# A change to a kernel

A Trainium2 kernel in raw Bass. Each change is traced through the code before it is run; then its result is given, and at the end why.

## The inputs

From the reference program:

~~~python
D_MODEL = 2048
BATCH = 1
SEQ = 256
DEPTH = 1
EPS = 1e-6
HEAD_DIM = 128
GLA_HEADS = 4
GLA_DK = 64
GLA_DV = 128
GLA_GATE_RANK = 16
GLA_TAU = 16.0
GLA_CHUNK = 64
DIL_HEADS = 12
DIL_PATTERNS = ((128, 1), (512, 4), (2048, 16))
ROPE_THETA = 500000.0
ROPE_DIM = HEAD_DIM // 4
MASK_VALUE = -1e30
PEER_HEADS = 8
PEER_NKEYS = 128
PEER_NEXPERTS = PEER_NKEYS * PEER_NKEYS
PEER_QDIM = 256
PEER_TOPK = 16
PEER_TOKEN_BLOCK = 128
GLA_QK_W = GLA_HEADS * GLA_DK
GLA_V_W = GLA_HEADS * GLA_DV
DIL_W = DIL_HEADS * HEAD_DIM
MIX_W = GLA_V_W + DIL_W
IN_SPLITS = (GLA_QK_W, GLA_QK_W, GLA_V_W, GLA_GATE_RANK, GLA_GATE_RANK, GLA_V_W, DIL_W, DIL_W, DIL_W)
IN_W = sum(IN_SPLITS)
DEPTH_2 = 2
EXPAND = 2
D_INNER = EXPAND * D_MODEL
PLE_DIM = 256
N_MIXERS = 2
POOL_WINDOWS = (2, 4, 8, 16)
N_POOL_GROUPS = len(POOL_WINDOWS)
POOL_GROUP_DIM = D_INNER // N_POOL_GROUPS
LRU_HEADS = 16
LRU_BLOCK = D_INNER // LRU_HEADS
CONV_WIDTH = 4
LRU_C = 8.0
RMS_EPS = 1e-6
def setup_inputs(seed=0):
    out = dict(first_inputs(seed))
    for name, value in second_inputs(seed + 1).items():
        if name != "x":
            out[name + "_2"] = value
    return out
def setup_inputs(seed=0):
    import zlib
    import numpy as np
    out = dict(_drawn_inputs(seed))
    spreads = {}
    factors = {'gla_bias_f': 3.072,
     'gla_bias_b': 2.828,
     'gla_out_g': 10.739,
     'q_norm_g': 6.163,
     'k_norm_g': 5.665,
     'conv_b_2': 3.192,
     'lru_ba_2': 61.381,
     'lru_bx_2': 36.427,
     'g_ple_in_2': 15.799,
     'norm2_g': 9.599,
     'g_post_2': 3.086,
     'pool_b_2': 3.018,
     'pool_scale_2': 4.132,
     'g_ple_out_2': 3.058}
    for name, (base, spread) in spreads.items():
        noise = np.random.default_rng([zlib.crc32(name.encode()), seed]).standard_normal(out[name].shape)
        drawn = base * np.exp(spread * noise) if base else spread * noise
        out[name] = jnp.asarray(drawn.astype(out[name].dtype))
    for name, factor in factors.items():
        out[name] = (out[name] * factor).astype(out[name].dtype)
    return out
~~~

## The kernel

This version passes the check below. Parts that the changes do not touch are left out, as marked.

~~~python
# ... lines 1 to 3 stand in the diff
FR = mybir.dt.float32r
U32 = mybir.dt.uint32
ALU = mybir.AluOpType
ACT = mybir.ActivationFunctionType
AX = mybir.AxisListType
T = 256
D = 2048
KD = 16
NRAW = 3
# ... lines 13 to 19 left out
VECS = [
    ("norm1_g", 16), ("norm2_g", 16), ("gla_bias", 4), ("gla_out_g", 4), ("q_norm_g", 1), ("k_norm_g", 1),
    ("g_pre_2", 32), ("g_post_2", 32), ("g_ple_in_2", 32), ("g_ple_out_2", 32),
    ("pool_b_2", 32), ("pool_scale_2", 32), ("conv_w_2", 128), ("conv_b_2", 32),
# ... lines 24 to 41 left out
C_L = [C_U1 + 56]
C_O = [C_L[0] + 80]
C_E = [C_O[0] + 32]
C_G = [C_E[0] + 2]
C_L.append(C_G[0] + 16)
C_O.append(C_L[1] + 72)
# ... lines 48 to 53 stand in the diff
    def __init__(self, sem, names):
        self.sem, self.names, self.k = sem, list(names), 0
        self.value = {n: i + 1 for i, n in enumerate(self.names)}
        assert len(self.value) == len(self.names)
    def one(self, name):
        assert self.names[self.k] == name, (name, self.names[self.k])
        self.k += 1
        return 1
    def at(self, name):
        return self.value[name]
def build(nc, d, out):
    place = {"at": 640}
    def put(name, shape, dt=F32):
        size = 4
        for x in shape[1:]:
            size *= x
        t = nc.alloc_sbuf_tensor_at(name, shape, dt, offset=place["at"])
        place["at"] += (size + 31) // 32 * 32
        assert place["at"] <= 229368, (name, place["at"])
        return t
    def sem(name):
        return nc.alloc_semaphore(name)
# ... lines 76 to 89 left out
    TMP = put("TMP", [128, 2, T])
    SP8 = put("SP8", [128, 3, 32])
    stream()
    base = place["at"]
# ... lines 94 to 105 left out
    QKV = put("QKV", [128, 3, 3, T])
# ... lines 107 to 136 left out
    ES = SP8[:, 0, 0:16]
    OA = put("OA", [128, 2, NB, 128])
    OB = put("OB", [128, 2, NB, 128])
    place["at"] = peer
    stream()
    CO = put("CO", [128, NC, 2, T], FR)
    place["at"] = base
    P = put("P", [128, 2, 2, T], FR)
    PT = put("PT", [128, 2, T])
    Y = put("Y", [128, 32, 2, T], FR)
    late = place["at"]
# ... lines 148 to 151 left out
    place["at"] = late
    UCS = put("UCS", [128, 2, 4, T])
    ZBS = put("ZBS", [128, 2, 4, T])
    RG = put("RG", [128, 4, T])
# ... lines 156 to 163 stand in the diff
    QY = GA[:, 40:56, :]
    SK = GA[:, 32:40, :].rearrange("p n t -> p (n t)").rearrange("p (c k) -> p c k", c=16)
    SC = GA[:, 56:72, :].rearrange("p n t -> p (n t)").rearrange("p (a c k) -> p a c k", a=2, c=16)
    BB, LS, E1, E2 = (XT[:, 4 * i:4 * i + 4, :] for i in range(4))
# ... lines 168 to 174 left out
    SM = TMP[:, :, :].rearrange("p s (a c) -> p s a c", a=2)
    SB = {0: SB0, 2: GA[:, 56:72, :], 4: OO, 6: EE, 8: OO}
    def vec(name, i=0, p0=0, p1=128):
        o = VOFF[name] + i
        return VEC[p0:p1, o:o + 1]
    order = []
    win = d["w_in"]
    for i in [8] + list(range(8)) + list(range(9, 13)):
        order.append(win[i])
    for h in range(12):
        for j in range(3):
            order.append(win[13 + 12 * j + h])
    order += [d["w_out"][i] for i in range(16)]
    order += [d["w_query"][i] for i in range(16)]
# ... lines 189 to 193 left out
    order += down_part(0) + up_part(0) + down_part(1) + up_part(1)
    w2 = d["w_in_2"]
    for g in range(4):
        order += [w2[8 * g + i] for i in range(8)]
        for hf in range(2):
            order += [w2[32 + 8 * g + 4 * hf + i] for i in range(4)]
            order += [d["pool_w"][4 * g + 2 * hf + i] for i in range(2)]
    for l in range(2):
        if l == 1:
            for g in range(8):
# ... lines 204 to 211 stand in the diff
    s_vec = sem("vec_landed")
    s_xt = [sem(f"xt_landed{i}") for i in range(4)]
    s_const = {n: sem(n + "_landed") for n in ("ones", "ident", "bias", "gmask", "rope", "rot", "scan", "gla_up",
                                              "iota", "sub_keys", "inv")}
# ... lines 216 to 224 left out
    s_used = sem("chunk_used")
    s_ah, s_al = sem("a_high_made"), sem("a_low_made")
    s_sq = sem("square_made")
# ... lines 228 to 234 left out
    s_zsig, s_zm = sem("z_sigmoid_made"), sem("z_multiplied")
    s_gsig, s_gm = sem("gate_sigmoid_made"), sem("gate_multiplied")
    s_om, s_eg, s_em = sem("o_scaled"), sem("e_times_gain"), sem("e_scaled")
    s_ev, s_eva = sem("evacuated_dve"), sem("evacuated_act")
    bank, need, EV, EVA = {}, {}, {}, {}
    held = {}
    def plan(key, b, by, value):
        bank[key], need[key] = b, held.get(b)
        held[b] = (by, value)
# ... lines 244 to 250 left out
    def plan_dve(key, b):
        nonlocal n_ev
        n_ev += 1
        EV[key] = n_ev
        plan(key, b, s_ev, n_ev)
    for c in range(C_GLA, C_WO):
        plan_dve(c, 5 if c == C_GLA + 3 else c % 3)
    for c in range(C_WO, C_D0):
        plan_dve(c, c % 4)
    for p in range(2):
        for c in range(C_DOWN[p], C_DOWN[p] + PARTS[p][1]):
            plan_dve(c, c % 4)
        for q in range(8):
            n_ev += 1
            EV["up", p, q] = n_ev
            plan(("up", p, q), up_bank(p, q), s_ev, n_ev)
    for l in range(2):
        k = 0
        for c in range(C_L[l], C_O[l]):
            x = (c - C_L[l]) % (9 if l else 20)
            if l == 0 and x in (12, 13, 18, 19):
                for o in range(2):
                    plan_dve((c, o), k % 4)
                    k += 1
# ... lines 275 to 289 stand in the diff
    a_free = {1: C_WO, 2: C_U1, 3: C_O[0], 4: C_L[1], 5: C_O[1]}
    PIECES = [(0, 2), (2, 4), (4, 8), (8, 12), (12, 16)]
    LAST_PIECES = [(0, 4), (4, 8), (8, 12), (12, 14), (14, 16)]
    def two(names):
# ... lines 294 to 296 left out
    ad_n = two(("nq", "nk", "r1", "r2", "r3", "sm", "mx", "rc", "m0", "m1", "hi", "lo"))
    AP = [Steps(sem(f"att_pe{w}"), ap_n[w]) for w in range(2)]
    AA = [Steps(sem(f"att_act{w}"), aa_n[w]) for w in range(2)]
    AD = [Steps(sem(f"att_dve{w}"), ad_n[w]) for w in range(2)]
    GP = Steps(sem("gla_pe"), ["up", "vt0", "vt1", "kt0", "kt1"] + [(x, k) for k in range(3) for x in ("sp", "st")]
               + [(x, h) for h in range(4) for x in ("sc0", "sc1", "o", "ss")])
    GS = Steps(sem("gla_act"), ["abs", "exp", "ln", "E1", "E2", "DC", "vn0", "vn1", "kn0", "kn1"]
               + [(x, h) for h in range(4) for x in ("er", "ot", "sq", "ln", "rs")])
    GL = Steps(sem("gla_dve"), ["z", "ls0", "ls", "scan", "bl", "rv", "bb", "ks"]
# ... lines 306 to 309 left out
    TP = Steps(sem("topk_pe"), [("sc", q, a) for q in range(4) for a in range(2)] + [("tr", a) for a in range(2)])
    TS = Steps(sem("topk_act"), [("sc", q, a) for q in range(4) for a in range(2)]
               + [x for a in range(2) for x in (("ex", a), ("ix", a, 0), ("ix", a, 1), ("ix", a, 2))])
    TD = Steps(sem("topk_dve"), [(s, a, hc) for q in range(4) for a in range(2) for hc in range(4 * q, 4 * q + 4)
# ... lines 314 to 339 left out
            coef_used[n_coef[p, i]] = C_UP[p] + i + 1
    L0 = Steps(sem("pool_dve"), ["up0"]
               + [x for g in range(4) for x in
                  [y for i in range(8) for y in [("s", g, i, k) for k in range(g + 1)]
# ... lines 344 to 355 stand in the diff
            e.dma_start(XT[:, 4 * i:4 * i + 4, :], x4[:, 4 * i:4 * i + 4, :]).then_inc(s_xt[i], 16)
        p2 = d["p_2"].rearrange("p (l k t) -> p l k t", l=2, k=2)
        piece(0)
        for c in range(NCH):
            if c >= NRAW:
                e.wait_ge(s_lo, c - NRAW + 1)
            e.dma_start(RAW[:, c % NRAW, :], order[c]).then_inc(s_raw[c % NRAW], 16)
# ... lines 363 to 399 left out
    def summed(e, m):
# ... lines 401 to 404 left out
        if m == 2:
            e.wait_ge(s_ev, EV["up", 1, 0])
# ... lines 407 to 433 left out
    def gla_pe(e, s):
        if s == 0:
            e.wait_ge(s_r, 2)
            e.wait_ge(s_ev, EV[C_GLA])
# ... lines 438 to 442 left out
        if s in (7, 8):
            src, nm = ((GV, "vt"), (KS, "kt"))[s - 7]
            if s == 7:
                e.wait_ge(s_const["ident"], 16)
                e.wait_ge(GL.sem, GL.at("z"))
                e.wait_ge(s_ev, EV[C_GLA + 8])
            else:
                e.wait_ge(GL.sem, GL.at(("ks", 3)))
            for hf in range(2):
                if s == 8:
                    e.wait_ge(GS.sem, GS.at(f"vn{hf}"))
# ... lines 454 to 457 left out
                ins.then_inc(GP.sem, GP.one(f"{nm}{hf}"))
# ... lines 459 to 543 left out
                e.wait_ge(AD[1 - w].sem, AD[1 - w].at(("lo", h - 1)))
# ... lines 545 to 585 left out
    def pe_out(e):
        n = 0
        for i in range(3):
            e.wait_ge(s_lo, C_WO + i + 1)
            wait_bank(e, C_WO + i)
            if i == 0:
                e.wait_ge(GS.sem, GS.at(("rs", 3)))
                e.wait_ge(GL.sem, GL.at(("lo", 3)))
            for k in range(12):
                if k >= 4 and i == 0:
                    e.wait_ge(AD[k % 2].sem, AD[k % 2].at(("lo", k - 4)))
# ... lines 597 to 612 left out
        for i in range(3):
            for k in range(12, 16):
                if i == 0:
                    e.wait_ge(AD[k % 2].sem, AD[k % 2].at(("lo", k - 4)))
# ... lines 617 to 630 left out
    def topk_pe(e, q, a):
        if q == 0 and a == 0:
            e.wait_ge(s_const["sub_keys"], 16)
        e.wait_ge(s_ev, EV[C_Q + 4 * q + 3])
# ... lines 635 to 641 left out
        ins.then_inc(TP.sem, TP.one(("sc", q, a)))
    def topk_index_pe(e, a):
        e.wait_ge(TD.sem, TD.at(("g2", a)))
        e.wait_ge(TS.sem, TS.at(("ix", 0, 2) if a else ("sc", 3, 1)))
# ... lines 646 to 690 left out
    def pe_pool(e):
        c0 = C_L[0]
        entering(e, 2, 2, c0)
        for g in range(4):
            for x in range(20):
                c = c0 + 20 * g + x
                if x in (12, 13, 18, 19):
                    e.wait_ge(L0.sem, L0.at(("lo", g, 7)))
# ... lines 699 to 706 left out
                        pass
    def wait_y(e, l, k):
        if l == 0:
            e.wait_ge(L0.sem, L0.at(("ly", k // 8, k % 8)))
# ... lines 711 to 729 stand in the diff
                e.wait_ge(s_lo, c + 1)
                for b in range(16):
                    ins = block(e, psum(("o", l, i)), c, b, Y, 16 * hf + b, hf == b == 0, hf == 1 and b == 15)
                ins.then_inc(s_used, 1)
# ... lines 734 to 749 left out
        c0, m = C_G[l], 5 + 4 * l
# ... lines 751 to 755 left out
    def pe_lru(e):
        c0 = C_L[1]
        entering(e, 6, 4, c0)
        for g in range(8):
            for x in range(9):
                c = c0 + 9 * g + x
                if x == 8:
# ... lines 763 to 765 left out
                    else:
                        e.wait_ge(RA.sem, RA.at(("ig", g - 1)))
                    for hh in range(2):
                        for ax in range(2):
                            for o in range(2):
                                for k in range(2):
                                    if ax == o == 0:
                                        e.wait_ge(L1.sem, L1.at(("lo", g, 2 * hh + k)))
# ... lines 774 to 780 left out
        e.wait_ge(RA.sem, RA.at(("ig", 6)))
# ... lines 782 to 795 left out
    def hi(e, c):
# ... lines 797 to 799 left out
        e.activation(WH[:, c % NSPL, :], RAW[:, c % NRAW, :], ACT.Copy).then_inc(s_hi, 1)
    def hi_to(e, c):
        while at_hi["n"] <= min(c, NCH - 1):
            hi(e, at_hi["n"])
            at_hi["n"] += 1
    def square(e, m, k, src):
# ... lines 806 to 811 left out
        e.activation(dst, src, ACT.Square).then_inc(s_sq, 1)
    def a_high(e, N, k, gain):
        if k == 0 and N:
            e.wait_ge(s_used, a_free[N])
        e.activation(A[:, k, 0, :], XT[:, k, :], ACT.Copy, scale=gain).then_inc(s_ah, 1)
    def norm(e, m):
# ... lines 818 to 823 left out
        e.activation(R[:, :], BANK[4][:, 0:T], ACT.Ln, bias=vec("eps"), scale=1.0 / D).then_inc(s_r, 1)
        e.wait_ge(s_r, 2 * m + 1)
        e.activation(R[:, :], R[:, :], ACT.Exp, scale=-0.5).then_inc(s_r, 1)
    def gla_act(e, s):
        if s == 1:
# ... lines 829 to 831 left out
            e.activation(E1[:, :, :], LS[:, :, :], ACT.Exp, scale=-1.0).then_inc(GS.sem, GS.one("exp"))
            e.wait_ge(GS.sem, GS.at("exp"))
            e.activation(E2[:, :, :], E1[:, :, :], ACT.Ln, bias=vec("one")).then_inc(GS.sem, GS.one("ln"))
        if s == 4:
            e.wait_ge(GL.sem, GL.at("bb"))
            e.activation(E1[:, :, :], BB[:, :, :], ACT.Exp).then_inc(GS.sem, GS.one("E1"))
            e.activation(E2[:, :, :], BB[:, :, :], ACT.Exp, scale=-1.0).then_inc(GS.sem, GS.one("E2"))
            e.activation(DC[:, :, :], BL[:, :, :], ACT.Exp).then_inc(GS.sem, GS.one("DC"))
        if s in (7, 8):
            dst, nm, pn = ((VN, "vn", "vt"), (KN, "kn", "kt"))[s - 7]
            for hf in range(2):
                e.wait_ge(GP.sem, GP.at(f"{pn}{hf}"))
                e.activation(dst[:, 2 * hf:2 * hf + 2, :, :],
                             BANK[3 + hf][:, :].rearrange("p (m s c) -> p m s c", m=2, s=2),
                             ACT.Copy).then_inc(GS.sem, GS.one(f"{nm}{hf}"))
        if 12 <= s < 28:
            h, w = (s - 12) // 4, (s - 12) % 4
            if w == 0:
                if h == 0:
                    e.wait_ge(GP.sem, GP.at("kt1"))
                e.activation(KS[:, h, :], GR[:, h, :], ACT.Exp, scale=-1.0).then_inc(GS.sem, GS.one(("er", h)))
            if w == 1:
                e.wait_ge(GP.sem, GP.at(("o", h)))
                e.activation(GV[:, h, :], BANK[4][:, 0:T], ACT.Copy).then_inc(GS.sem, GS.one(("ot", h)))
                e.activation(BB[:, h, :], BANK[4][:, 0:T], ACT.Square).then_inc(GS.sem, GS.one(("sq", h)))
# ... lines 857 to 863 left out
            e.wait_ge(GL.sem, GL.at(("lo", 3)))
# ... lines 865 to 883 left out
            e.wait_ge(AD[w].sem, AD[w].at(("mx", h)))
# ... lines 885 to 933 left out
    def act_out(e):
# ... lines 935 to 940 left out
        for n in range(16):
            hi_to(e, C_WO + n + (3 if n < 3 else 2))
            e.wait_ge(s_ev, EV[C_WO + n])
# ... lines 944 to 955 left out
    def topk_scores(e, q, a):
        e.wait_ge(TP.sem, TP.at(("sc", q, a)))
        e.activation(SC[:, a, 4 * q:4 * q + 4, :], BANK[5 + a][:, :].rearrange("p (c k) -> p c k", c=4),
                     ACT.Copy).then_inc(TS.sem, TS.one(("sc", q, a)))
    def gates_out(e, q):
# ... lines 961 to 966 left out
        e.activation(ST[:, s, :, w * NB:w * NB + NB].rearrange("p j t -> p t j"),
                     BANK[5 + q % 2][:, :].rearrange("p (t j) -> p t j", t=NB), ACT.Copy).then_inc(s_gev, 1)
# ... lines 969 to 973 left out
        s, before = r % 2, p0 + 8 * (r - 1)
# ... lines 975 to 980 left out
    def gelu(e, p, jj):
        c = C_DOWN[p] + jj
        e.wait_ge(s_ev, EV[c])
        if p == 0 and jj == 32:
            e.wait_ge(TP.sem, TP.at(("sc", 3, 1)))
# ... lines 986 to 989 left out
        e.activation(GA[:, jj, :], TMP[:, n_gelu[p, jj] % 2, :], ACT.Gelu_apprx_tanh).then_inc(s_gelu, 1)
    def down_act(e, p):
        for jj in range(PARTS[p][1]):
# ... lines 993 to 999 left out
            for a in range(2):
                if p == 0 and c == topk_end[a]:
                    e.wait_ge(TD.sem, TD.at(("g1", a)))
                    e.activation(IX[:, 2, :], IX[:, 2, :], ACT.Exp).then_inc(TS.sem, TS.one(("ex", a)))
                if p == 0 and c == topk_end[a] + 1:
                    e.wait_ge(TP.sem, TP.at(("tr", a)))
                    for x, dst in enumerate((I1T, I2T, GTT)):
                        e.activation(dst[:, a * 128:a * 128 + 128], BANK[7][:, x * 128:x * 128 + 128],
                                     ACT.Copy).then_inc(TS.sem, TS.one(("ix", a, x)))
# ... lines 1009 to 1017 left out
    def coef_hi(e, p, i):
# ... lines 1019 to 1022 left out
        e.activation(CO[:, (k - 1) % NC, 0, :], GA[:, i, :], ACT.Copy).then_inc(s_ch, 1)
# ... lines 1024 to 1039 left out
    def act_softplus(e):
        lam = VEC[:, VOFF["lru_L_2"]:VOFF["lru_L_2"] + 32]
        e.wait_ge(s_vec, 16)
        e.activation(SP8[:, 1, :], lam, ACT.Abs).then_inc(s_sp8[0], 1)
        e.wait_ge(s_sp8[0], 1)
        e.activation(SP8[:, 0, :], SP8[:, 1, :], ACT.Exp, scale=-1.0).then_inc(s_sp8[0], 1)
        e.wait_ge(s_sp8[1], 1)
        e.activation(SP8[:, 2, :], SP8[:, 1, :], ACT.Ln).then_inc(s_sp8[0], 1)
    def act_pool(e):
        c0 = C_L[0]
        for q in range(8):
            e.wait_ge(s_ev, EV["up", 1, q])
            for k in (2 * q, 2 * q + 1):
                a_high(e, 2, k, vec("g_pre_2", k))
            if q == 4:
                hi_to(e, c0 + 2)
        for k in range(KD):
            square(e, 2, k, XT[:, k, :])
        hi_to(e, c0 + 3)
        norm(e, 2)
        act_softplus(e)
        for g in range(4):
            for x in range(20):
                c = c0 + 20 * g + x
                if g or x > 1:
                    hi_to(e, c + 2)
                if x in (8, 9, 10, 11, 14, 15, 16, 17):
                    i = x - 8 if x < 12 else x - 10
                    e.wait_ge(s_ev, EV[c])
# ... lines 1069 to 1090 stand in the diff
        norm(e, m)
    def e_out(e, l, x):
        e.wait_ge(s_used, C_E[l] + x + 1)
        for q in range(4):
            e.activation(EE[:, 8 * x + 2 * q:8 * x + 2 * q + 2, :],
                         BANK[bank["e", l, x, q]][:, :].rearrange("p (a t) -> p a t", a=2), ACT.Copy).then_inc(s_eva, 1)
    def a_high_piece(e, N, done, k0, k1, gain):
        e.wait_ge(s_upd, done)
        for k in range(k0, k1):
            a_high(e, N, k, vec(gain[0], gain[1] + k))
    def act_ple(e, l):
        c0, N, gain = C_G[l], 3 + 2 * l, ("g_ple_in_2", 16 * l)
        hi_to(e, c0)
        a_high_piece(e, N, 10 * l + 1, 0, 2, gain)
        hi_to(e, c0 + 1)
# ... lines 1106 to 1112 left out
    def act_gate(e, l):
        c0, m = C_G[l], 5 + 4 * l
# ... lines 1115 to 1120 left out
        def sig(i):
            e.wait_ge(s_ev, EV[c0 + i])
            e.activation(TMP[:, i % 2, :], TMP[:, i % 2, :], ACT.Sigmoid).then_inc(s_gsig, 1)
# ... lines 1124 to 1126 left out
        def gain(i):
            e.wait_ge(s_sq, 16 * m + i + 1)
            e.activation(EE[:, i, :], EE[:, i, :], ACT.Copy, scale=vec("g_ple_out_2", 16 * l + i)).then_inc(s_eg, 1)
# ... lines 1130 to 1139 left out
        if l == 0:
            for x, (k0, k1) in enumerate(PIECES):
                if x == 1:
                    hi_to(e, c0 + 18)
                a_high_piece(e, 4, 5 + x + 1, k0, k1, ("g_pre_2", 16))
    def recur_act(e, g, x):
        if x == 0:
            e.wait_ge(s_used, C_L[1] + 9 * g + 9)
            if g:
                e.wait_ge(RD.sem, RD.at(("zy", g - 1)))
            for ax, dst, bn, nm in ((0, RG, "lru_ba_2", "rg"), (1, IG, "lru_bx_2", "ig")):
                for hh in range(2):
                    for o in range(2):
                        i = 2 * hh + o
# ... lines 1154 to 1174 stand in the diff
            if k == 10:
                hi_to(e, c0 + 3)
            square(e, 6, k, XT[:, k, :])
        norm(e, 6)
        for g in range(8):
            for x in range(9):
# ... lines 1181 to 1194 stand in the diff
        act_query(e)
        act_peer(e)
        act_pool(e)
        act_oproj(e, 0)
# ... lines 1199 to 1205 left out
    def lo(e, c):
        e.wait_ge(s_hi, c + 1)
        e.tensor_tensor(WL[:, c % NSPL, :], RAW[:, c % NRAW, :], WH[:, c % NSPL, :].bitcast(F32),
                        ALU.subtract).then_inc(s_lo, 1)
    def lo_to(e, c):
        while at_lo["n"] <= min(c, NCH - 1):
            lo(e, at_lo["n"])
            at_lo["n"] += 1
    def a_low(e, N, k, gain):
        e.wait_ge(s_ah, 16 * N + k + 1)
        e.scalar_tensor_tensor(A[:, k, 1, :], XT[:, k, :], gain, A[:, k, 0, :].bitcast(F32), ALU.mult,
                               ALU.subtract).then_inc(s_al, 1)
    def fold(e, m, i):
        S, w = SB[m], 4
        if i < 3:
            e.wait_ge(s_sq, 16 * m + 4 * i + 8)
# ... lines 1222 to 1226 left out
        e.tensor_tensor(S[:, 0:w, :], S[:, 0:w, :], rest, ALU.add).then_inc(s_acc, 1)
    def add_square(e, m, k):
        e.wait_ge(s_sq, 16 * m + k + 1)
        if k == 1:
            e.wait_ge(s_sum, m - 1)
            e.tensor_tensor(ACC[:, :], SQ[:, 0, :], SQ[:, 1, :], ALU.add).then_inc(s_acc, 1)
        elif k > 1:
            e.wait_ge(s_acc, acc0[m] + k - 1)
            e.tensor_tensor(ACC[:, :], ACC[:, :], SQ[:, k % 2, :], ALU.add).then_inc(s_acc, 1)
    def gla_dve(e, s):
        B4 = BB[:, :, :].rearrange("p n (c j) -> p n c j", c=4)
        if s == 0:
            e.wait_ge(GP.sem, GP.at("up"))
            e.wait_ge(s_sq, 16)
# ... lines 1241 to 1244 left out
        if s == 2:
            e.wait_ge(GS.sem, GS.at("ln"))
            e.scalar_tensor_tensor(BB[:, :, :], BB[:, :, :], 0.0, E2[:, :, :], ALU.min, ALU.subtract).then_inc(
# ... lines 1248 to 1296 left out
        if 12 <= s < 28:
            h, w = (s - 12) // 4, (s - 12) % 4
            if w == 0:
                e.wait_ge(s_const["gmask"], 16)
                for tb in range(2):
# ... lines 1302 to 1306 left out
                    e.tensor_tensor(SM[:, tb, 0, :], SM[:, tb, 0, :], SM[:, tb, 1, :], ALU.add).then_inc(
                        GL.sem, GL.one((f"ad{tb}", h)))
            if w == 1:
                e.wait_ge(GS.sem, GS.at(("er", h)))
                e.tensor_scalar(KS[:, h, :], KS[:, h, :], 1.0, None, ALU.add).then_inc(GL.sem, GL.one(("r1", h)))
# ... lines 1312 to 1315 left out
            if w == 3:
                ot = GV[:, h, :]
                e.wait_ge(GS.sem, GS.at(("rs", h)))
                e.scalar_tensor_tensor(ot, ot, vec("gla_out_g", h), BB[:, h, :], ALU.mult, ALU.mult).then_inc(
# ... lines 1320 to 1323 left out
                e.tensor_copy(M[:, h, 0, :], ot).then_inc(GL.sem, GL.one(("hi", h)))
                e.wait_ge(GL.sem, GL.at(("hi", h)))
                e.tensor_tensor(M[:, h, 1, :], ot, M[:, h, 0, :].bitcast(F32), ALU.subtract).then_inc(
                    GL.sem, GL.one(("lo", h)))
    def att_dve(e, x, h):
        w, s = h % 2, h % 3
        S, qk = AD[w], QKV[:, s, 0:2, :]
# ... lines 1331 to 1352 left out
            e.tensor_reduce(A5[:, w, 0], A1[:, w], AX.X, ALU.max, negate=True).then_inc(S.sem, S.one(("mx", h)))
# ... lines 1354 to 1362 left out
            e.tensor_copy(M[:, 4 + h, 0, :], BANK[7][:, 0:T]).then_inc(S.sem, S.one(("hi", h)))
            e.wait_ge(S.sem, S.at(("hi", h)))
            e.tensor_tensor(M[:, 4 + h, 1, :], BANK[7][:, 0:T], M[:, 4 + h, 0, :].bitcast(F32),
                            ALU.subtract).then_inc(S.sem, S.one(("lo", h)))
    def scaled(e, c, dst, m, p1=128):
        e.wait_ge(s_used, c + 1)
        e.wait_ge(s_r, 2 * m + 2)
        e.tensor_tensor(dst, psum(c)[0:p1], R[0:p1, :], ALU.mult).then_inc(s_ev, 1)
# ... lines 1371 to 1444 left out
                    e.wait_ge(TS.sem, TS.at(("sc", q, a)))
# ... lines 1446 to 1509 left out
            e.wait_ge(TS.sem, TS.at(("ex", a)))
# ... lines 1511 to 1556 left out
    def coef_lo(e, p, i):
        k = n_coef[p, i]
        e.wait_ge(s_ch, k)
        e.tensor_tensor(CO[:, (k - 1) % NC, 1, :], GA[:, i, :], CO[:, (k - 1) % NC, 0, :].bitcast(F32),
                        ALU.subtract).then_inc(s_cl, 1)
    def up_dve(e, p):
# ... lines 1563 to 1571 left out
        for q in range(8):
# ... lines 1573 to 1576 left out
            e.tensor_tensor(XT[:, 2 * q:2 * q + 2, :], XT[:, 2 * q:2 * q + 2, :],
                            BANK[up_bank(p, q)][:, :].rearrange("p (a t) -> p a t", a=2), ALU.add).then_inc(s_ev, 1)
# ... lines 1579 to 1586 left out
    def dve_softplus(e):
# ... lines 1588 to 1591 left out
        e.tensor_scalar(Y_, E_, 1.0, None, ALU.add).then_inc(s, 1)
        e.wait_ge(s_sp8[0], 3)
        e.scalar_tensor_tensor(E_, Y_, -1.0, E_, ALU.add, ALU.subtract).then_inc(s, 1)
# ... lines 1595 to 1599 left out
        e.tensor_tensor(M_, M_, E_, ALU.subtract).then_inc(s, 1)
        e.tensor_scalar(Y_, lam, -1.0, 0.0, ALU.mult, ALU.max).then_inc(s, 1)
        e.wait_ge(s, 6)
        e.tensor_tensor(Y_, Y_, M_, ALU.add).then_inc(s, 1)
# ... lines 1604 to 1607 left out
        c0 = C_L[0]
# ... lines 1609 to 1630 left out
    def pool_u(e, g, i, c):
# ... lines 1632 to 1634 left out
        e.wait_ge(s_ev, EV[c])
        src = 0
        for k in range(g + 1):
            dst, sh = 1 + k % 2, 1 << k
            e.tensor_tensor(UP[:, dst, 16:16 + T], UP[:, src, 16:16 + T], UP[:, src, 16 - sh:16 + T - sh],
                            ALU.add).then_inc(L0.sem, L0.one(("s", g, i, k)))
            e.wait_ge(L0.sem, L0.at(("s", g, i, k)))
            src = dst
        e.scalar_tensor_tensor(TMP[:, s, :], UP[:, src, 16:16 + T], 1.0 / w, UP[:, 0, 16:16 + T], ALU.mult,
                               ALU.subtract).then_inc(L0.sem, L0.one(("df", g, i)))
# ... lines 1645 to 1650 left out
        e.tensor_tensor(TMP[:, s, 0:16], UP[:, src, 16:32], UP[:, 0, 16:32], ALU.subtract).then_inc(
            L0.sem, L0.one(("fy", g, i)))
        e.wait_ge(L0.sem, L0.at(("fy", g, i)))
        e.tensor_copy(DD[:, i, 0, :], TMP[:, s, :]).then_inc(L0.sem, L0.one(("hi", g, i)))
        e.wait_ge(L0.sem, L0.at(("hi", g, i)))
        e.tensor_tensor(DD[:, i, 1, :], TMP[:, s, :], DD[:, i, 0, :].bitcast(F32), ALU.subtract).then_inc(
            L0.sem, L0.one(("lo", g, i)))
    def pool_y(e, g, i0, c):
        e.wait_ge(s_used, c + 1)
        for o in range(2):
            i = i0 + o
            n, s = 8 * g + i, i % 2
            e.tensor_scalar(TMP[:, s, :], psum((c, o)), vec("pool_b_2", n), vec("pool_scale_2", n), ALU.add,
                            ALU.mult).then_inc(s_ev, 1)
            e.wait_ge(s_ev, EV[c, o])
            e.wait_ge(s_silu, n + 1)
            e.tensor_tensor(TMP[:, s, :], TMP[:, s, :], ZS[:, i % 4, :], ALU.mult).then_inc(
                L0.sem, L0.one(("zm", g, i)))
            e.wait_ge(L0.sem, L0.at(("zm", g, i)))
            e.tensor_copy(Y[:, n, 0, :], TMP[:, s, :]).then_inc(L0.sem, L0.one(("hy", g, i)))
            e.wait_ge(L0.sem, L0.at(("hy", g, i)))
# ... lines 1672 to 1697 stand in the diff
            e.tensor_tensor(OO[:, k0:k1, :], OO[:, k0:k1, :], R[:, :].unsqueeze(1).broadcast_to([128, k1 - k0, T]),
                            ALU.mult).then_inc(s_om, 1)
            e.wait_ge(s_om, 5 * l + x + 1)
            e.tensor_tensor(XT[:, k0:k1, :], XT[:, k0:k1, :], OO[:, k0:k1, :], ALU.add).then_inc(s_upd, 1)
        def lows(x):
            for k in range(*PIECES[x]):
                a_low(e, 3 + 2 * l, k, vec("g_ple_in_2", 16 * l + k))
# ... lines 1705 to 1707 left out
        lo_to(e, C_G[l])
        lows(0)
        lo_to(e, C_G[l] + 1)
# ... lines 1711 to 1714 left out
        lo_to(e, C_G[l] + 2)
# ... lines 1716 to 1718 left out
    def dve_gate(e, l):
        c0, m = C_G[l], 5 + 4 * l
        def mul(i):
            e.wait_ge(s_gsig, 16 * l + i + 1)
            e.tensor_tensor(EE[:, i, :], EE[:, i, :], TMP[:, i % 2, :], ALU.mult).then_inc(s_gm, 1)
# ... lines 1724 to 1743 left out
        for x, (k0, k1) in enumerate(PIECES if l == 0 else LAST_PIECES):
# ... lines 1745 to 1747 left out
            e.tensor_tensor(XT[:, k0:k1, :], XT[:, k0:k1, :], EE[:, k0:k1, :], ALU.add).then_inc(s_upd, 1)
            if l == 0 and x:
                for k in range(*PIECES[x - 1]):
                    a_low(e, 4, k, vec("g_pre_2", 16 + k))
                if x == 2:
                    lo_to(e, c0 + 18)
        if l == 0:
            for k in range(*PIECES[4]):
                a_low(e, 4, k, vec("g_pre_2", 16 + k))
            fold(e, 6, 0)
            lo_to(e, c0 + 19)
            for i in range(1, 4):
                fold(e, 6, i)
    def recur_dve(e, g, x):
        S, UC, ZB = RD, UCS[:, g % 2], ZBS[:, g % 2]
# ... lines 1763 to 1834 stand in the diff
        topk = topk_dve(e)
        dve_query(e, topk)
        dve_peer(e, topk)
        dve_pool(e)
# ... lines 1839 to 1866 left out
def _layout(np, x):
# ... lines 1868 to 1914 left out
    bias = np.where(cnt > 0, np.log(np.maximum(cnt, 1.0)), -1e30).astype(f)
# ... lines 1916 to 1924 left out
    c2, s2 = np.concatenate([c, c], 0), np.concatenate([-s, s], 0)
# ... lines 1926 to 1947 left out
~~~

## The check

Each version is built for the chip and then run in the instruction-level simulator with its race detector on. The run must end, and the outputs must be finite and agree with the reference within bounds. A version can fail by a data race, a semaphore race, a deadlock, NaN or inf, wrong values, a read of memory that it has not written, or a refusal by the build. The simulator fills memory that was never written with NaN and refuses most reads of bytes that still belong to an earlier tile.

## Change 1, to the kernel above

~~~diff
--- before.py
+++ after.py
@@ -1,3 +1,4 @@
+import itertools
 import concourse.bass as bass
 from concourse import mybir
 F32 = mybir.dt.float32
@@ -48,6 +49,8 @@
 C_E.append(C_O[1] + 32)
 C_G.append(C_E[1] + 2)
 NCH = C_G[1] + 16
+LEAD = [4, 7]
+O_END = [[C_O[l] + (LEAD[l] + i if i < LEAD[l] else 2 * i + 1) for i in range(16)] for l in range(2)]
 C_DOWN = [C_D0, C_D1]
 C_UP = [C_U0, C_U1]
 class Steps:
@@ -156,8 +159,10 @@
     IG = put("IG", [128, 4, T])
     place["at"] = late
     OO = put("OO", [128, 16, T])
+    place["at"] = base + 4096 + 2048
+    YQ = put("YQ", [128, 32, 2, T])
     place["at"] = base
-    UQ = put("UQ", [128, 4 + T])
+    UQ = put("UQ", [128, 2, 4 + T])
     place["at"] = base + 4096 + 2048 + 49152
     EE = put("EE", [128, 16, T])
     BANK = [nc.alloc_psum_tensor(f"PS{i}", [128, 512], F32) for i in range(8)]
@@ -204,8 +209,8 @@
                 order += [w2[64 + 4 * g + i] for i in range(4)]
                 order += [w2[96 + 4 * g + i] for i in range(4)]
                 order += [d["lru_w"][g]]
-        order += [d["w_out_2"][32 * l + 2 * i + c] for c in range(2) for i in range(4)]
-        order += [d["w_out_2"][32 * l + i] for i in range(8, 32)]
+        order += [d["w_out_2"][32 * l + 2 * i + c] for c in range(2) for i in range(LEAD[l])]
+        order += [d["w_out_2"][32 * l + i] for i in range(2 * LEAD[l], 32)]
         order += [d["w_ple"][2 * l + i] for i in range(2)]
         order += [d["w_gate"][16 * l + i] for i in range(16)]
     assert len(order) == NCH, (len(order), NCH)
@@ -275,15 +280,16 @@
             elif l == 0 or x < 8:
                 plan_dve(c, k % 4)
                 k += 1
+        turn = itertools.cycle((0, 1, 2, 3, 5, 6, 7))
         for i in range(16):
-            plan(("o", l, i), i % 4, s_sq, 16 * (3 + 4 * l) + i + 1)
+            plan(("o", l, i), next(turn), s_sq, 16 * (3 + 4 * l) + i + 1)
         for x in range(2):
             for q in range(4):
                 n_eva += 1
                 EVA[l, x, q] = n_eva
-                plan(("e", l, x, q), (5, 6, 7, 0)[q] if x else q, s_eva, n_eva)
+                plan(("e", l, x, q), next(turn), s_eva, n_eva)
         for c in range(C_G[l], C_G[l] + 16):
-            plan_dve(c, c % 4)
+            plan_dve(c, next(turn))
     r_last = {1: (s_ev, EV[C_WO - 1]), 2: (s_ev, EV[C_D1 + 55]), 3: (s_ev, EV[C_L[0] + 77]),
               4: (s_om, 5), 5: (s_ev, EV[C_G[0] + 15]), 6: (s_em, 5), 7: (s_ev, EV[C_L[1] + 70]),
               8: (s_om, 10), 9: (s_ev, EV[C_G[1] + 15])}
@@ -344,12 +350,13 @@
                    + [(s, g, i) for s in ("df", "fx", "fy", "hi", "lo")]]
                   + [(s, g, i) for i in range(8) for s in ("zm", "hy", "ly")]])
     s_silu = sem("silu_made")
-    L1 = Steps(sem("lru_dve"), ["u0"] + [(s, g, i) for g in range(8) for i in range(4)
-                                         for s in ("c3", "c2", "c1", "c0", "hi", "lo")])
-    RD = Steps(sem("recur_dve"), [(x, g) for g in range(8) for x in
-                                  ("ui", "q0", "v0", "q1", "v1", "q2", "v2", "q3", "v3", "mx", "us", "sc", "zy",
-                                   "hi", "lo")])
-    RA = Steps(sem("recur_act"), [(x, g) for g in range(8) for x in ("rg", "ig", "th", "ex", "sr")])
+    RECUR_END = [(0,), (1,), (2, 3), (5, 6), (7,), (8,)]
+    L1 = Steps(sem("lru_dve"), ["u0"] + [(s, g, i) for g in range(8) for j in range(5)
+                                         for s, i in (("lo", j - 1), ("c2", j), ("c1", j), ("c0", j)) if 0 <= i < 4])
+    LA = Steps(sem("lru_act"), [(s, g, i) for g in range(8) for j in range(5)
+                                for s, i in (("c3", j), ("hi", j - 1)) if 0 <= i < 4])
+    RD = Steps(sem("recur_dve"), [(x, g) for g in range(8) for x in ("ui", "v", "us", "sc", "zy", "lo")])
+    RA = Steps(sem("recur_act"), [(x, g) for g in range(8) for x in ("rg", "ig", "th", "ex", "q", "mx", "sr", "hi")])
     def sp_program(e):
         x4 = d["xt"].rearrange("p (k t) -> p k t", k=KD)
         def piece(i):
@@ -711,19 +718,21 @@
         else:
             e.wait_ge(RD.sem, RD.at(("lo", k // 4)))
     def pe_oproj(e, l):
-        c0 = C_O[l]
+        c0, n = C_O[l], LEAD[l]
         for hf in range(2):
-            for i in range(4):
-                c = c0 + 4 * hf + i
+            for i in range(n):
+                c = c0 + n * hf + i
                 if hf == 0:
                     wait_bank(e, ("o", l, i))
+                    if l and i == 4:
+                        e.wait_ge(RA.sem, RA.at(("ig", 7)))
                 e.wait_ge(s_lo, c + 1)
                 for b in range(16):
                     if i == 0:
                         wait_y(e, l, 16 * hf + b)
                     ins = block(e, psum(("o", l, i)), c, b, Y, 16 * hf + b, hf == b == 0, hf == 1 and b == 15)
                 ins.then_inc(s_used, 1)
-        for i in range(4, 16):
+        for i in range(n, 16):
             wait_bank(e, ("o", l, i))
             for hf in range(2):
                 c = c0 + 2 * i + hf
@@ -1069,22 +1078,19 @@
                     e.activation(ZS[:, i % 4, :], ZS[:, i % 4, :], ACT.Silu).then_inc(s_silu, 1)
     def act_oproj(e, l):
         c0, m = C_O[l], 3 + 4 * l
-        if l == 1:
-            hi_to(e, c0 + 2)
-            recur_act(e, 7, 0)
-            recur_act(e, 7, 2)
-            hi_to(e, c0 + 3)
-            recur_act(e, 7, 6)
-        for i in range(4):
-            hi_to(e, c0 + i + 2)
-            if i == 2:
+        for j in range(LEAD[l]):
+            hi_to(e, c0 + j + 2)
+            if l == 1 and j < len(RECUR_END):
+                for x in RECUR_END[j]:
+                    recur_act(e, 7, x)
+            if j == 3:
                 e.wait_ge(s_pt[l], 16)
                 if l:
                     e.wait_ge(s_used, C_E[0] + 2)
                 e.activation(P[:, :, 0, :], PT[:, :, :], ACT.Copy).then_inc(s_ph, 1)
         for i in range(16):
-            for c in ((c0 + 4 + i,) if i < 4 else (c0 + 2 * i, c0 + 2 * i + 1)):
-                hi_to(e, c + 2)
+            c = O_END[l][i]
+            hi_to(e, c + 2)
             e.wait_ge(s_used, c + 1)
             e.activation(OO[:, i, :], psum(("o", l, i)), ACT.Copy, scale=vec("g_post_2", 16 * l + i))
             square(e, m, i, psum(("o", l, i)))
@@ -1154,21 +1160,29 @@
                         ins = e.activation(dst[:, i, :], BANK[4 + 2 * hh + ax][:, o * T:o * T + T], ACT.Sigmoid,
                                            bias=vec(bn, 4 * g + i))
                 ins.then_inc(RA.sem, RA.one((nm, g)))
-        if x == 2:
-            e.wait_ge(RD.sem, RD.at(("ui", g)))
+        if x == 1:
+            e.wait_ge(RA.sem, RA.at(("ig", g)))
             e.wait_ge(s_sp8[1], 8)
             for i in range(4):
                 n = 4 * g + i
-                ins = e.activation(IG[:, i, :], RG[:, i, :], ACT.Tanh, scale=SP8[:, 1, n:n + 1])
+                ins = e.activation(YQ[:, n, 0, :], RG[:, i, :], ACT.Tanh, scale=SP8[:, 1, n:n + 1])
             ins.then_inc(RA.sem, RA.one(("th", g)))
-            e.wait_ge(RA.sem, RA.at(("th", g)))
             for i in range(4):
                 n = 4 * g + i
                 ins = e.activation(RG[:, i, :], RG[:, i, :], ACT.Exp, scale=SP8[:, 2, n:n + 1])
             ins.then_inc(RA.sem, RA.one(("ex", g)))
-        if x == 6:
-            e.wait_ge(RD.sem, RD.at(("mx", g)))
+        if x == 2:
+            e.wait_ge(RA.sem, RA.at(("ex", g)))
+            e.activation(YQ[:, 4 * g:4 * g + 4, 1, :], RG[:, :, :], ACT.Square).then_inc(
+                RA.sem, RA.one(("q", g)))
+        if x == 3:
+            e.wait_ge(RD.sem, RD.at(("v", g)))
+            e.activation(IG[:, :, :], IG[:, :, :], ACT.Relu).then_inc(RA.sem, RA.one(("mx", g)))
+            e.wait_ge(RA.sem, RA.at(("mx", g)))
             e.activation(IG[:, :, :], IG[:, :, :], ACT.Sqrt).then_inc(RA.sem, RA.one(("sr", g)))
+        if x == 7:
+            e.wait_ge(RD.sem, RD.at(("zy", g)))
+            e.activation(Y[:, 4 * g:4 * g + 4, 0, :], ZBS[:, g % 2], ACT.Copy).then_inc(RA.sem, RA.one(("hi", g)))
     def act_lru(e):
         c0 = C_L[1]
         for k in range(KD):
@@ -1181,14 +1195,24 @@
                 c = c0 + 9 * g + x
                 if g or x > 1:
                     hi_to(e, c + 2)
-                if g:
-                    recur_act(e, g - 1, x)
-                if 4 <= x < 8:
-                    i = x - 4
-                    e.wait_ge(s_ev, EV[c])
+                if 1 <= x < 5:
+                    n = 4 * g + x - 1
+                    e.wait_ge(s_ev, EV[c - 1])
+                    e.activation(UCS[:, g % 2, x - 1, :], UQ[:, n % 2, 4:4 + T], ACT.Identity,
+                                 bias=vec("conv_b_2", n), scale=vec("conv_w_2", 96 + n)).then_inc(
+                        LA.sem, LA.one(("c3", g, x - 1)))
+                if 5 <= x:
+                    i = x - 5
+                    e.wait_ge(s_ev, EV[c - 1])
                     if 4 * g + i >= 2:
                         e.wait_ge(s_zm, 4 * g + i - 1)
                     e.activation(TMP[:, i % 2, :], ZBS[:, g % 2, i, :], ACT.Sigmoid).then_inc(s_zsig, 1)
+                if 2 <= x < 6:
+                    e.wait_ge(L1.sem, L1.at(("c0", g, x - 2)))
+                    e.activation(Y[:, 4 * g + x - 2, 0, :], UCS[:, g % 2, x - 2, :], ACT.Copy).then_inc(
+                        LA.sem, LA.one(("hi", g, x - 2)))
+                if g:
+                    recur_act(e, g - 1, x)
     def act_program(e):
         act_first(e)
         act_out(e)
@@ -1672,26 +1696,21 @@
             e.tensor_tensor(Y[:, n, 1, :], TMP[:, s, :], Y[:, n, 0, :].bitcast(F32), ALU.subtract).then_inc(
                 L0.sem, L0.one(("ly", g, i)))
     def dve_oproj(e, l):
-        c0 = C_O[l]
+        c0, m = C_O[l], 3 + 4 * l
         if l == 1:
-            lo_to(e, c0 + 2)
-            recur_dve(e, 7, 1)
-            recur_dve(e, 7, 4)
-            recur_dve(e, 7, 5)
-            recur_dve(e, 7, 6)
-            lo_to(e, c0 + 3)
-            recur_dve(e, 7, 7)
-            recur_dve(e, 7, 8)
+            z_mult(e, 7, 3)
         for c in range(c0, C_E[l]):
-            if c0 + 6 < c < c0 + 10:
-                add_square(e, 3 + 4 * l, c - c0 - 6)
-            if c > c0 + 10 and (c - c0) % 2:
-                add_square(e, 3 + 4 * l, (c - c0 - 3) // 2)
+            for i in range(1, 16):
+                if O_END[l][i] + 2 == c:
+                    add_square(e, m, i)
             lo_to(e, c + 2)
+            if l == 1 and c - c0 < len(RECUR_END):
+                for x in RECUR_END[c - c0]:
+                    recur_dve(e, 7, x)
             if c == c0 + 3:
                 e.wait_ge(s_ph, l + 1)
                 e.tensor_tensor(P[:, :, 1, :], PT[:, :, :], P[:, :, 0, :].bitcast(F32), ALU.subtract).then_inc(s_pl, 1)
-        add_square(e, 3 + 4 * l, 15)
+        add_square(e, m, 15)
     def dve_ple(e, l):
         def update(x):
             k0, k1 = PIECES[x]
@@ -1763,72 +1782,70 @@
         if x == 1:
             e.wait_ge(RA.sem, RA.at(("ig", g)))
             e.tensor_tensor(UC, UC, IG[:, :, :], ALU.mult).then_inc(S.sem, S.one(("ui", g)))
-        if x in (4, 5):
-            e.wait_ge(RA.sem, RA.at(("ex", g)))
-            for i in (2 * (x - 4), 2 * (x - 4) + 1):
-                if i:
-                    e.wait_ge(S.sem, S.at((f"v{i - 1}", g)))
-                e.tensor_tensor(UQ[:, 4:4 + T], RG[:, i, :], RG[:, i, :], ALU.mult).then_inc(
-                    S.sem, S.one((f"q{i}", g)))
-                e.wait_ge(S.sem, S.at((f"q{i}", g)))
-                e.scalar_tensor_tensor(IG[:, i, :], UQ[:, 4:4 + T], 1.0, IG[:, i, :], ALU.add, ALU.mult).then_inc(
-                    S.sem, S.one((f"v{i}", g)))
-        if x == 6:
-            e.wait_ge(S.sem, S.at(("v3", g)))
-            e.tensor_scalar(IG[:, :, :], IG[:, :, :], 0.0, None, ALU.max).then_inc(S.sem, S.one(("mx", g)))
-        if x == 7:
+        if x == 3:
+            e.wait_ge(RA.sem, RA.at(("q", g)))
+            e.wait_ge(S.sem, S.at(("ui", g)))
+            e.scalar_tensor_tensor(IG[:, :, :], YQ[:, 4 * g:4 * g + 4, 1, :], 1.0, YQ[:, 4 * g:4 * g + 4, 0, :],
+                                   ALU.add, ALU.mult).then_inc(S.sem, S.one(("v", g)))
+        if x == 5:
             e.wait_ge(RA.sem, RA.at(("sr", g)))
             e.tensor_tensor(UC, UC, IG[:, :, :], ALU.mult).then_inc(S.sem, S.one(("us", g)))
             e.wait_ge(S.sem, S.at(("us", g)))
-            for i in range(4):
+            for i in range(2):
+                e.tensor_tensor_scan(IG[:, i, :], RG[:, i, :], UC[:, i, :], 0.0, ALU.mult, ALU.add)
+        if x == 6:
+            for i in range(2, 4):
                 ins = e.tensor_tensor_scan(IG[:, i, :], RG[:, i, :], UC[:, i, :], 0.0, ALU.mult, ALU.add)
             ins.then_inc(S.sem, S.one(("sc", g)))
-        if x == 8:
-            n0 = 4 * g
             e.wait_ge(S.sem, S.at(("sc", g)))
             e.wait_ge(s_zm, 4 * g + 4)
             e.tensor_tensor(ZB, ZB, IG[:, :, :], ALU.mult).then_inc(S.sem, S.one(("zy", g)))
-            e.wait_ge(S.sem, S.at(("zy", g)))
-            e.tensor_copy(Y[:, n0:n0 + 4, 0, :], ZB).then_inc(S.sem, S.one(("hi", g)))
-            e.wait_ge(S.sem, S.at(("hi", g)))
-            e.tensor_tensor(Y[:, n0:n0 + 4, 1, :], ZB, Y[:, n0:n0 + 4, 0, :].bitcast(F32), ALU.subtract).then_inc(
-                S.sem, S.one(("lo", g)))
-    def lru_u(e, g, i, c):
-        UC, n = UCS[:, g % 2], 4 * g + i
-        scaled(e, c, UQ[:, 4:4 + T], 6)
-        e.wait_ge(s_ev, EV[c])
-        e.tensor_scalar(UC[:, i, :], UQ[:, 4:4 + T], vec("conv_w_2", 96 + n), vec("conv_b_2", n), ALU.mult,
-                        ALU.add).then_inc(L1.sem, L1.one(("c3", g, i)))
+        if x == 8:
+            e.wait_ge(RA.sem, RA.at(("hi", g)))
+            e.tensor_tensor(Y[:, 4 * g:4 * g + 4, 1, :], ZB, Y[:, 4 * g:4 * g + 4, 0, :].bitcast(F32),
+                            ALU.subtract).then_inc(S.sem, S.one(("lo", g)))
+    def lru_conv(e, g, i):
+        n = 4 * g + i
+        UC, U = UCS[:, g % 2, i, :], UQ[:, n % 2, :]
         for k in (2, 1, 0):
-            e.wait_ge(L1.sem, L1.at((f"c{k + 1}", g, i)))
-            e.scalar_tensor_tensor(UC[:, i, :], UQ[:, 1 + k:1 + k + T], vec("conv_w_2", 32 * k + n), UC[:, i, :],
-                                   ALU.mult, ALU.add).then_inc(L1.sem, L1.one((f"c{k}", g, i)))
-        e.wait_ge(L1.sem, L1.at(("c0", g, i)))
-        e.tensor_copy(Y[:, n, 0, :], UC[:, i, :]).then_inc(L1.sem, L1.one(("hi", g, i)))
-        e.wait_ge(L1.sem, L1.at(("hi", g, i)))
-        e.tensor_tensor(Y[:, n, 1, :], UC[:, i, :], Y[:, n, 0, :].bitcast(F32), ALU.subtract).then_inc(
+            if k == 2:
+                e.wait_ge(LA.sem, LA.at(("c3", g, i)))
+            else:
+                e.wait_ge(L1.sem, L1.at((f"c{k + 1}", g, i)))
+            e.scalar_tensor_tensor(UC, U[:, 1 + k:1 + k + T], vec("conv_w_2", 32 * k + n), UC, ALU.mult,
+                                   ALU.add).then_inc(L1.sem, L1.one((f"c{k}", g, i)))
+    def lru_low(e, g, i):
+        n = 4 * g + i
+        e.wait_ge(LA.sem, LA.at(("hi", g, i)))
+        e.tensor_tensor(Y[:, n, 1, :], UCS[:, g % 2, i, :], Y[:, n, 0, :].bitcast(F32), ALU.subtract).then_inc(
             L1.sem, L1.one(("lo", g, i)))
+    def z_mult(e, g, i):
+        e.wait_ge(s_zsig, 4 * g + i + 1)
+        ZB = ZBS[:, g % 2, i, :]
+        e.tensor_tensor(ZB, ZB, TMP[:, i % 2, :], ALU.mult).then_inc(s_zm, 1)
     def dve_lru(e):
         c0 = C_L[1]
-        e.memset(UQ[:, 0:4], 0.0).then_inc(L1.sem, L1.one("u0"))
+        e.memset(UQ[:, :, 0:4], 0.0).then_inc(L1.sem, L1.one("u0"))
         e.wait_ge(L1.sem, L1.at("u0"))
         for g in range(8):
-            ZB = ZBS[:, g % 2]
-            def z_mult(i):
-                e.wait_ge(s_zsig, 4 * g + i + 1)
-                e.tensor_tensor(ZB[:, i, :], ZB[:, i, :], TMP[:, i % 2, :], ALU.mult).then_inc(s_zm, 1)
             for x in range(9):
                 c = c0 + 9 * g + x
+                if 1 <= x < 5:
+                    scaled(e, c - 1, UQ[:, (4 * g + x - 1) % 2, 4:4 + T], 6)
+                if 5 <= x:
+                    scaled(e, c - 1, ZBS[:, g % 2, x - 5, :], 6)
+                if 2 <= x < 6:
+                    lru_low(e, g, x - 2)
+                if 6 <= x:
+                    z_mult(e, g, x - 6)
+                if g:
+                    if x == 0:
+                        z_mult(e, g - 1, 3)
+                    recur_dve(e, g - 1, x)
                 if g or x > 1:
                     lo_to(e, c + 2)
-                if g:
-                    recur_dve(e, g - 1, x)
-                if x < 4:
-                    lru_u(e, g, x, c)
-                if 4 <= x < 8:
-                    scaled(e, c, ZB[:, x - 4, :], 6)
-                if x > 4:
-                    z_mult(x - 5)
+                if 1 <= x < 5:
+                    lru_conv(e, g, x - 1)
     def dve_program(e):
         dve_first(e)
         dve_out(e)
~~~

### Trace

1. Hunks, in order.
   - `itertools` import.
   - `LEAD=[4,7]` and `O_END`.
   - `YQ`, an F32 view at base+6144; `UQ` grows to two slots.
   - `w_out_2` chunk order uses `LEAD`.
   - The o, e and gate banks come from a `turn` over 0,1,2,3,5,6,7.
   - Step lists `L1`, `RD`, `RA` are rewritten and `LA` is new.
   - `pe_oproj` takes 7 leads for l=1 and adds a wait on `("ig",7)`.
   - `act_oproj`/`dve_oproj` interleave group 7's tail through `RECUR_END`.
   - `recur_act`, `recur_dve`, `act_lru` and `dve_lru` are re-split between ScalarE and VectorE.

2. Space. P takes 2·2·256·4 = 4096 bytes and PT 2048. Y takes 65536, from base+6144 to base+71680, and `YQ` covers exactly those bytes. `UQ` takes 2·260·4 = 2080 bytes, so it stays inside P and clear of PT. `EE` covers Y entries 24..31, as before. `OO`'s 16384 bytes are exactly UCS plus ZBS.

3. Do the step lists match the programs?
   - `LA` for j=0..4 is c3(0); c3(1),hi(0); c3(2),hi(1); c3(3),hi(2); hi(3). ScalarE at x=1..5 issues that.
   - `L1` is conv(0); lo(0),conv(1); and so on to lo(3). VectorE calls `lru_low(x-2)` before `lru_conv(x-1)`. Equal.
   - `RD`: ui at x=1, v at 3, us at 5, sc and zy at 6, lo at 8. Equal.
   - `RA`: rg, ig at 0; th, ex at 1; q at 2; mx, sr at 3; hi at 7. Equal.
   - The `RECUR_END` order is 0,1,2,3,5,6,7,8; x=4 is empty in both functions.

4. Order inside one LRU step.
   - x=1: VectorE scales chunk c-1 into `UQ[n%2]` and raises `s_ev`. ScalarE waits `EV[c - 1]` and makes c3. `lru_conv` waits `LA` c3 before c2.
   - x=2: VectorE scales and then waits hi(g,0). ScalarE first does c3(g,1), then waits c0(g,0), finished in VectorE's step 1. No cycle.
   - x=3: VectorE's `lru_low(1)` waits hi(g,1), which ScalarE issues before `recur_act`'s wait for v. VectorE then reaches v. No cycle.
   - x=7: ScalarE waits zy, from VectorE's x=6. x=8: VectorE waits hi, from ScalarE's x=7.

5. Can `UQ[n%2]` be overwritten while n-2 is still read? `lru_low` of n-2, one step earlier, waits `LA` hi(n-2), which waits c0(n-2), which follows c3(n-2). Both readers are finished. At a group boundary the same waits lie even further back.

6. UCS reuse. c3(g,0) writes UCS[g%2], last used by group g-2's us and scans. At x=0 of g, `recur_act(g-1,0)` waits `RD.at(("zy", g - 2))`, after those uses. The write of ui follows ig, which follows PE's chunk 8, which waited for `L1` lo. For ZBS, lo(g-2) waits ScalarE's hi(g-2), and the v step at x=3 of g waits ui(g-1), a higher `RD` count than lo(g-2). The scaling at x=5 is therefore safe.

7. `YQ` over Y. Tanh writes `YQ[:, n, 0, :]` after `s_used` passes chunk 8 of that group, so PE has finished with those Y entries. v waits q, whose count exceeds th and ex, so all inputs are written. The Y high copy waits zy, after v; the Y low write waits hi. No stale or unwritten read appears. Algebraically, v is still (a²+1)·tanh, as before, and c3 keeps the same weight and bias. `Identity` with [128,1] scale and bias is a legal ACTIVATE form.

8. The wait on `th` before Exp is removed. Does Exp into `RG[:, i]` race Tanh's read of it? This is a write after a read on one engine. The Trainium skill's PSUM page says ScalarE's queue is strict FIFO, while its warning about missing waits concerns reads of freshly written data. Tanh now writes `YQ`, which Exp does not touch, so no read-after-write remains. The four reads come first in the FIFO, and three other activations separate each pair. Exp to Square does need a wait and has `RA.at(("ex", g))`. v overwrites IG after waiting ui. How strictly a detector treats the Tanh/Exp pair is the remaining doubt.

9. z path. Sigmoid i=3 runs at x=8 and waits `s_zm` ≥ 4g+2, reached by z_mult(1) at x=7. z_mult(g,3) runs at x=0 of g+1, or at the head of `dve_oproj` for g=7. zy waits 4g+4, satisfied by then. TMP slot 0 is rewritten for the next group only after `s_zm` ≥ 4g+3.

10. Banks. `turn` indices 0..15 are o, 16..23 e, 24..39 gate; index 24 is bank 3 and 39 is bank 5. Bank 4, the norm bank, is skipped. Gate chunks of l=0 now occupy 5,6,7, which LRU chunk 8 writes without a planned wait. PE there waits `L1` lo(0,·), reached only after VectorE raised later `s_ev` counts that ScalarE's c3 waited for. Ordered. For l=1, o(0..6) take 0,1,2,3,5,6,7. Before bank 5, PE waits `RA.at(("ig", 7))`, the last sigmoid read of banks 4..7. PE lines for e and gate are left out; the printed evacuations use `bank[...]`.

11. Tail of l=1, run by hand. PE chunks c0..c0+6 need only Y entries 0..15 (lo up to group 3). Chunk c0+7 reaches Y entry 31 and needs lo(7).
    - j=0: ScalarE rg, ig. j=1: th, ex; VectorE ui. j=2: q, then v, then mx, sr. j=3: us, scans, zy. j=4: ScalarE hi. j=5: VectorE lo.
    - The splits needed by then go up to c0+7; each needs only freed slots from chunks PE can finish without lo(7). NSPL and `hi`'s waits are left out, but the lookahead of two is unchanged.
    No cycle.

12. `O_END` for l=1 is 7..13, then 15,17..31; the order list and the `pe_oproj` indices agree with it. The adds fall at +10..+15, then +17 and on, with i=14 at +31 and i=15 after the loop. Square 8 at c0+17 needs add 6, at c0+15: earlier. For l=0 the adds fall at 7, 8, 9, 11..31, as in the old conditions.

13. OO over UCS/ZBS: the first OO write of l=1 waits `s_used` for chunk c0+7, which waited lo(7). P over `UQ`: at j=3 all conv reads are finished, because hi(7,3) waited c0(7,3). VectorE's P low waits `s_ph`.

14. Weighing. No fault was reached. The riskiest new access is the `YQ` scratch over Y, closed by `e.wait_ge(s_used, C_L[1] + 9 * g + 9)`. Next are banks 5..7 in the l=1 leads, closed by the wait on `("ig", 7)`. The dropped `th` wait leaves a write after read on one engine, and step 8's doubt about the detector remains. The forecast is a pass.

Verdict before the run: it passes the check (chance of passing: 83 in 100).

### Result

The version passed the check. It also gave the right result on a Trainium2 chip.

## Why change 1 passed

A near version failed with a data race:

~~~text
RaceCondition: Single-core race (core 0)
READ(RG_112) without proper synchronization with prior op WRITE(RG_112) which is Activation instruction #1269, but this READ is only synchronized with Activation instructions through #1268.
Prior Instruction I-35313 : ACT Activation wait:S[chunk_used]>=476 out=[dt.float32@RG_112_set:[[1024, 128], [1, 256]]] in=[dt.float32@PS4_set:[[512, 128], [1, 256]], dt.float32@VEC_54_set+394:[[492, 128], [1, 1]], 1, 0] func=ActivationFunctionType.Sigmoid 
[cut]
~~~

From that version to this one:

~~~diff
--- before.py
+++ after.py
@@ -1162,4 +1162,5 @@
                 ins.then_inc(RA.sem, RA.one((nm, g)))
         if x == 1:
+            e.wait_ge(RA.sem, RA.at(("ig", g)))
             e.wait_ge(s_sp8[1], 8)
             for i in range(4):
@@ -1784,4 +1785,5 @@
         if x == 3:
             e.wait_ge(RA.sem, RA.at(("q", g)))
+            e.wait_ge(S.sem, S.at(("ui", g)))
             e.scalar_tensor_tensor(IG[:, :, :], YQ[:, 4 * g:4 * g + 4, 1, :], 1.0, YQ[:, 4 * g:4 * g + 4, 0, :],
                                    ALU.add, ALU.mult).then_inc(S.sem, S.one(("v", g)))
~~~

ScalarE's `recur_act` is where this could most easily break, in every group and not only in the tail. At `x == 0` it writes RG with Sigmoid. At `x == 1` its Tanh and Exp read RG, and no step of another engine that waits for `ig` now lies between. The old Tanh waited for VectorE's `ui`, which itself waited for `ig`. With that wait gone, `e.wait_ge(RA.sem, RA.at(("ig", g)))` keeps the order.

The near version lacks that line. It also lacks the `ui` wait before `v`, which orders accesses to IG and does not bear on this message. Its message names a Sigmoid write of RG, Activation instruction #1269 (I-35313), and a later READ synchronized only through #1268. The message is cut before it names the reader; it is likely the first Tanh, `RG[:, i, :]` with `i` 0. The remaining wait, `e.wait_ge(s_sp8[1], 8)`, concerns softplus only.

The rule comes from the message and a skill page: issue order on one engine does not make a written result safe to read. The Trainium skill's VectorE page reports a stale ScalarE accumulator read without a semaphore. It has no measurement for this full-tile case. The near version on a chip: not run.

The trace in hindsight. The forecast was right. The deciding matter was same-engine order in RG. Step 8 handled Tanh/Exp and Exp/Square, but never quoted the `ig` wait ahead of Tanh, which closes the Sigmoid-to-Tanh read that failed in the near version; "no read-after-write remains" covered only the Tanh/Exp pair. Step 14 ranked the `YQ` scratch first instead. The pass settles step 8's open doubt: the checker accepts Exp overwriting `RG[:, i]` after Tanh's read without a `th` wait. Steps 10 and 11 rested partly on left-out lines: PE's e and gate code, NSPL and the waits in `hi`.

To carry over. When a change drops a ScalarE wait on another engine's step, check whether that wait also ordered ScalarE's own earlier writes before its next reads. If it did, look for a direct semaphore wait on the producing step.
